# A change to a kernel

A Trainium2 kernel in Tile. Each change is traced through the code before it is run; then its result is given, and at the end why.

## The inputs

From the reference program:

~~~python
D_MODEL = 1024
BATCH = 1
SEQ = 256
DEPTH = 2
N_MIXERS = 2
POOL_WINDOWS = (2, 4, 8, 16)
POOL_GROUPS = len(POOL_WINDOWS)
POOL_GROUP_DIM = D_MODEL // POOL_GROUPS
N_HEADS = 16
N_KV_GROUPS = 4
HEADS_PER_GROUP = N_HEADS // N_KV_GROUPS
HEAD_DIM = D_MODEL // N_HEADS
Q_DIM = N_HEADS * HEAD_DIM
KV_DIM = N_KV_GROUPS * HEAD_DIM
N_BRANCHES = 3
IN_PROJ_DIM = Q_DIM + 2 * N_BRANCHES * KV_DIM + N_BRANCHES * N_HEADS
CMP_STRIDE = 16
CMP_BLOCK = 2 * CMP_STRIDE
CMP_HIDDEN = 2 * HEAD_DIM
SEL_BLOCK = 64
SEL_TOP_N = 16
WINDOW = 512
Q_BLOCK = 64
FORCE_BONUS = 1.0e3
NEG_INF = -1.0e30
ROPE_THETA = 10000.0
ATTN_SCALE = HEAD_DIM ** -0.5
D_FF = 2816
N_EXPERTS = 8
TOP_K = 2
D_FF_EXPERT = 3584
LN_EPS = 1e-5
ALPHA = (2 * DEPTH) ** 0.25
BETA = (8 * DEPTH) ** -0.25
kernel_name = "hybrid_pool_nsa_moe_deepnorm"
_drawn_inputs = setup_inputs
def setup_inputs(seed: int = 0) -> dict:
    key = jax.random.key(seed)
    keys = iter(jax.random.split(key, 32))
    nrm = lambda shape, s: jax.random.normal(next(keys), shape, jnp.float32) * s
    na = (DEPTH + 1) // 2
    nb = DEPTH // 2
    return {
        "x": nrm((BATCH, SEQ, D_MODEL), 1.0),
        "ln_g": 1.0 + nrm((DEPTH, 2, D_MODEL), 0.05),
        "ln_b": nrm((DEPTH, 2, D_MODEL), 0.02),
        "pool_w": nrm((na, POOL_GROUPS, POOL_GROUP_DIM, POOL_GROUP_DIM), BETA * POOL_GROUP_DIM ** -0.5),
        "pool_scale": 1.0 + nrm((na, D_MODEL), 0.1),
        "nsa_w_in": nrm((nb, D_MODEL, IN_PROJ_DIM), D_MODEL ** -0.5),
        "nsa_pe_k": nrm((nb, CMP_BLOCK, HEAD_DIM), 0.1),
        "nsa_w1_k": nrm((nb, CMP_BLOCK * HEAD_DIM, CMP_HIDDEN), (CMP_BLOCK * HEAD_DIM) ** -0.5),
        "nsa_w2_k": nrm((nb, CMP_HIDDEN, HEAD_DIM), CMP_HIDDEN ** -0.5),
        "nsa_pe_v": nrm((nb, CMP_BLOCK, HEAD_DIM), 0.1),
        "nsa_w1_v": nrm((nb, CMP_BLOCK * HEAD_DIM, CMP_HIDDEN), (CMP_BLOCK * HEAD_DIM) ** -0.5),
        "nsa_w2_v": nrm((nb, CMP_HIDDEN, HEAD_DIM), CMP_HIDDEN ** -0.5),
        "nsa_w_out": nrm((nb, Q_DIM, D_MODEL), BETA * Q_DIM ** -0.5),
        "ffn_w_gu": nrm((na, D_MODEL, 2 * D_FF), D_MODEL ** -0.5),
        "ffn_w_down": nrm((na, D_FF, D_MODEL), BETA * D_FF ** -0.5),
        "moe_router": nrm((nb, D_MODEL, N_EXPERTS), D_MODEL ** -0.5),
        "moe_w_gu": nrm((nb, N_EXPERTS, D_MODEL, 2 * D_FF_EXPERT), D_MODEL ** -0.5),
        "moe_w_down": nrm((nb, N_EXPERTS, D_FF_EXPERT, D_MODEL), BETA * D_FF_EXPERT ** -0.5),
    }
def setup_inputs(seed=0):
    import zlib
    import numpy as np
    out = dict(_drawn_inputs(seed))
    spreads = {}
    factors = {'nsa_pe_k': 23.788, 'nsa_pe_v': 4.115}
    for name, (base, spread) in spreads.items():
        noise = np.random.default_rng([zlib.crc32(name.encode()), seed]).standard_normal(out[name].shape)
        drawn = base * np.exp(spread * noise) if base else spread * noise
        out[name] = __import__('jax').numpy.asarray(drawn.astype(out[name].dtype))
    for name, factor in factors.items():
        out[name] = (out[name] * factor).astype(out[name].dtype)
    return out
~~~

## The kernel

This version passes the check below. Parts that the changes do not touch are left out, as marked.

~~~python
import math
from contextlib import ExitStack
import numpy as np
import concourse.bass as bass
import concourse.tile as tile
from concourse import mybir
from concourse._compat import with_exitstack
F32 = mybir.dt.float32
F32R = mybir.dt.float32r
BF16 = mybir.dt.bfloat16
I32 = mybir.dt.int32
U32 = mybir.dt.uint32
AF = mybir.ActivationFunctionType
ALU = mybir.AluOpType
AX = mybir.AxisListType
P = 128
T = 256
D = 1024
KC = 8
# ... lines 20 to 25 left out
HD = 64
NE = 8
FE = 3584
SMALL = 64
EXT = 32
CAP = SMALL + EXT
# ... lines 32 to 35 left out
BIG = 1000.0
RS = 64 / 9
_COLS = {}
def _layout():
    at = 0
    for name, n in (("ident", 128), ("iota", 128), ("iotaE", 192), ("iota8", 8), ("places", 8), ("caps", 8),
# ... lines 42 to 48 left out
def constants():
    c = np.zeros((P, _NCOL), np.float32)
    def put(name, a):
        at, n = _COLS[name]
# ... lines 53 to 56 left out
    put("ident", np.eye(P))
    put("causal", np.where(i[None, :] <= i[:, None], 0.0, NEG))
    put("upper", (i[:, None] < i[None, :]).astype(np.float32))
    put("iota", np.broadcast_to(i[None, :] - BIG, (P, P)))
    e = np.concatenate([i[:SMALL], i[SMALL:CAP], i[SMALL:CAP], i[:SMALL]])
    put("iotaE", np.broadcast_to(e[None, :] - BIG, (P, 192)))
    put("places", np.broadcast_to(np.array([0, 2, 3, 4, 5, 6, 7, 8])[None, :], (P, 8)))
    put("caps", np.broadcast_to(np.array([CAP, SMALL] * 4)[None, :], (P, 8)))
    put("iota8", np.broadcast_to(np.arange(8)[None, :], (P, 8)))
    half = HD // 2
    freqs = np.power(np.float32(10000.0), -np.arange(half, dtype=np.float32) / np.float32(half)).astype(np.float32)
    pos = np.arange(T, dtype=np.float32)
    ang = (pos[:, None] * freqs[None, :]).astype(np.float32).astype(np.float64)
    put("cos", np.cos(ang).reshape(2, P, half).transpose(1, 0, 2))
    put("sin", np.sin(ang).reshape(2, P, half).transpose(1, 0, 2))
# ... lines 72 to 77 left out
    put("anyc", valid.any(axis=1).astype(np.float32).reshape(2, P).T)
    rep = np.zeros((64, 2, 128), np.float32)
    for G in range(2):
# ... lines 81 to 87 left out
    put("bd", bd)
    t = np.arange(T)
    A = np.zeros((P, 4, T), np.float32)
    B = np.zeros((P, 4, P), np.float32)
    for g, w in enumerate(WINDOWS):
        m = ((t[None, :] - t[:, None] < w) & (t[None, :] >= t[:, None])).astype(np.float32)
        m = m / np.minimum(t + 1, w).astype(np.float32)[None, :]
        m = (m - np.eye(T, dtype=np.float32)).astype(np.float32)
        assert not m[P:, :P].any()
        A[:, g] = m[:P]
        B[:, g] = m[P:, P:]
    put("pool0", A[:, :, :P])
    put("pool1", A[:, :, P:])
    put("poolB", B)
    return c
class Units:
# ... lines 104 to 110 stand in the diff
        for _ in range(k):
            if self.at == len(self.specs):
                return
            src, n, own, name, whole = self.specs[self.at]
            i = self.at
            self.at += 1
# ... lines 117 to 124 stand in the diff
                self.high.append((raw, None, raw, n, name))
                continue
            if own is None:
                H = self.hl.tile([P, 2048], F32R, tag="wh", name=f"wh{i}")
                L = self.hl.tile([P, 2048], F32R, tag="wl", name=f"wl{i}")
            else:
                H, L = own()
            self.nc.scalar.activation(H[:, :n], raw[:, :n], AF.Copy)
            self.high.append((H, L, raw, n, name))
    def low(self, k=1, pool=False):
        for _ in range(k):
            if not self.high:
                return
            H, L, raw, n, name = self.high.pop(0)
            if L is not None:
                eng = self.nc.gpsimd if pool else self.nc.vector
                eng.tensor_sub(L[:, :n], raw[:, :n], H[:, :n].bitcast(F32))
# ... lines 142 to 145 left out
    def ahead(self, k=1, pool=False):
        for _ in range(k):
            self.fetch()
            self.low(pool=pool)
            while self.at < len(self.specs) and self.specs[self.at][3] is not None:
# ... lines 151 to 155 left out
def hybrid_trunk(ctx: ExitStack, tc: tile.TileContext, a, out):
    nc = tc.nc
    PSUM = bass.MemoryType.PSUM
    ctx.enter_context(tc.manual_schedule())
    cp = ctx.enter_context(tc.tile_pool(name="cp", bufs=1))
    actp = ctx.enter_context(tc.tile_pool(name="actp", bufs=1))
    lnp = ctx.enter_context(tc.tile_pool(name="lnp", bufs=1))
    small = ctx.enter_context(tc.tile_pool(name="small", bufs=2))
    rp = ctx.enter_context(tc.tile_pool(name="rp", bufs=1))
    rawp = ctx.enter_context(tc.tile_pool(name="rawp", bufs=4))
    front = ctx.enter_context(ExitStack())
    nsa = ctx.enter_context(ExitStack())
    W = Units(nc, front.enter_context(tc.tile_pool(name="hlp", bufs=3)))
    W.raw = [(rawp, "raw")]
# ... lines 170 to 172 left out
    cst = front.enter_context(tc.tile_pool(name="cstp", bufs=1)).tile([P, ncst], F32, name="cst")
    def C(name, rows=P):
        at, n = _COLS[name]
        return keep[:rows, at:at + n] if at < nkeep else cst[:rows, at - nkeep:at - nkeep + n]
    ident = C("ident")
    TS = [slice(t * P, (t + 1) * P) for t in range(2)]
    NS = [slice(n * 512, (n + 1) * 512) for n in range(2)]
    def row(src, i=0):
        return bass.AP(tensor=src.tensor, offset=src.offset + i * D, ap=[[0, P], [1, D]])
    def ln_load(i, eng):
        t = lnp.tile([P, 2, D], F32, tag="ln", name=f"ln{i}")
        eng.dma_start(t[:, 0, :], row(a["ln_g"], i))
        eng.dma_start(t[:, 1, :], row(a["ln_b"], i))
        return t[:, 0, :], t[:, 1, :]
# ... lines 187 to 190 left out
    class Norm:
        def __init__(self, r, x, fs, gb, dst, i):
            self.r, self.x, self.fs, self.gb, self.dst, self.i = r, x, fs, gb, dst, i
            self.stats = small.tile([P, 2, 6], F32, tag="stats", name=f"stats{i}")
            self.mv = small.tile([P, 2], F32, tag="mv", name=f"mv{i}")
            self.rstd = None
        def half(self, h):
            r, s = self.r, NS[h]
            if self.fs is not None:
                nc.vector.scalar_tensor_tensor(r[:, s], self.x[:, s], ALPHA, self.fs[h], op0=ALU.mult, op1=ALU.add)
            nc.vector.bn_stats(self.stats[:, h, :], r[:, s])
        def centre(self, h):
            r, s = self.r, NS[h]
            nc.vector.scalar_tensor_tensor(r[:, s], r[:, s], self.mv[:, 0:1], self.gb[0][:, s], op0=ALU.subtract,
                                           op1=ALU.mult)
        def steps(self):
            i, mv = self.i, self.mv
            v = small.tile([P, 1], F32, tag="v", name=f"v{i}")
            y = [small.tile([P, 1], F32, tag=f"y{k}", name=f"y{k}_{i}") for k in range(3)]
            w = [small.tile([P, 1], F32, tag=f"w{k}", name=f"w{k}_{i}") for k in range(4)]
            self.rstd = y[2]
            r = [lambda: nc.vector.bn_aggr(mv, self.stats.rearrange("p a b -> p (a b)")),
                 lambda: nc.vector.tensor_scalar(v, mv[:, 1:2], EPS, RS ** 6, op0=ALU.add, op1=ALU.mult),
                 lambda: nc.vector.tensor_scalar(y[0].bitcast(I32), v.bitcast(I32), -0.5, float(0x5F3759DF),
                                                 op0=ALU.mult, op1=ALU.add)]
            for k in range(2):
                def third(k=k, z=RS ** k):
                    return [lambda: nc.vector.scalar_tensor_tensor(w[2 * k], y[k], v, y[k], op0=ALU.mult, op1=ALU.mult),
                            lambda: nc.vector.scalar_tensor_tensor(w[2 * k + 1], w[2 * k], -z * 10 / 3, w[2 * k],
                                                                   op0=ALU.add, op1=ALU.mult),
                            lambda: nc.vector.scalar_tensor_tensor(y[k + 1], w[2 * k + 1], 5 * z * z, y[k],
                                                                   op0=ALU.add, op1=ALU.mult)]
                r += third()
            return r
        def scale(self, mids={}):
            for k, z in enumerate(self.steps()):
                z()
                if k in mids:
                    mids[k]()
        def final(self, h):
            s = NS[h]
            nc.vector.scalar_tensor_tensor(self.dst[:, s], self.r[:, s], self.rstd, self.gb[1][:, s], op0=ALU.mult,
                                           op1=ALU.add)
    def layer_norm(r, x, fs, gb, dst, i, after=None):
        n = Norm(r, x, fs, gb, dst, i)
        for h in range(2):
            n.half(h)
        n.scale({3: lambda: n.centre(0), 6: lambda: n.centre(1)})
        for h in range(2):
            n.final(h)
            if after is not None:
                after(h)
    def transposed(src, t, q, H, L, bank, later=False):
        for j in range(4):
            c = 4 * q + j
            nc.tensor.transpose(bank[:, j * P:(j + 1) * P], src[:, c * P:(c + 1) * P], ident)
# ... lines 247 to 256 left out
    def own(pool, *tags):
# ... lines 258 to 280 left out
    def of_expert(name, p, u, cols=None):
        def src():
            if p and p not in expert:
                expert[p] = nc.values_load(orderI[0:1, p:p + 1], engines=[mybir.EngineType.SP],
                                           skip_runtime_bounds_check_because="a permutation of 0 to 7",
                                           min_val=0, max_val=NE - 1)
# ... lines 287 to 291 left out
        for G in range(4):
# ... lines 293 to 303 left out
    with tc.tile_pool(name="psf", bufs=2, space=PSUM) as psf:
# ... lines 305 to 310 left out
        with tc.tile_pool(name="poolp", bufs=1) as pp:
# ... lines 312 to 324 left out
            gb = ln_load(0, nc.sync)
# ... lines 326 to 367 left out
        gb = ln_load(1, nc.gpsimd)
        nc.gpsimd.dma_start(cst, a["consts"][:, nkeep:_COLS["pool0"][0]])
        kp = nsa.enter_context(tc.tile_pool(name="nsak", bufs=1))
        with tc.tile_pool(name="ffnp", bufs=2) as fp:
# ... lines 372 to 437 left out
        nc.scalar.activation(small.tile([P, 1], F32, tag="v", name="table"), ident[:, :1], AF.Exp)
# ... lines 439 to 457 left out
        wp = nsa.enter_context(tc.tile_pool(name="nsaw", bufs=4, reuse_waits="tile"))
# ... lines 459 to 466 left out
        rt = lnp.tile([P, 4, 512], F32, tag="ln", name="rt")
# ... lines 468 to 571 left out
    psn = nsa.enter_context(tc.tile_pool(name="psn", bufs=1, space=PSUM, reuse_waits="tile"))
# ... lines 573 to 650 left out
        pt = bank("T", "pkcT")
# ... lines 652 to 658 left out
        for G in range(2):
            nc.tensor.matmul(pr[:, G * 64:(G + 1) * 64], rep[:, G, :], vc, start=True, stop=True)
        for G in range(2):
# ... lines 662 to 682 left out
        nc.vector.reduce_max(mx, s3, axis=AX.X)
        nc.vector.tensor_sub(s3, s3, mx[:, :, None].to_broadcast([P, 16, 16]))
        nc.scalar.activation(sc, sc, AF.Exp, scale=SCALE)
# ... lines 686 to 694 left out
        pt = bank("T", f"pct{G}")
# ... lines 696 to 705 left out
        for part in range(3):
# ... lines 707 to 717 left out
        at = slice(2 + 2 * part, 4 + 2 * part) if part else slice(0, 4)
# ... lines 719 to 749 left out
        pt = bank("T", f"pt{k}{part}")
# ... lines 751 to 769 left out
        for part in range(2):
# ... lines 771 to 826 left out
    ones = rp.tile([P, 1], F32, name="ones")
# ... lines 828 to 838 left out
        pt = bank("T", "lsum")
# ... lines 840 to 845 left out
    for part in range(3):
# ... lines 847 to 871 left out
    half = silu_part(1, ph)
# ... lines 873 to 891 left out
    gb = ln_load(2, nc.gpsimd)
# ... lines 893 to 923 left out
        W.low(1, pool=True)
    comb = rp.tile([P, 2, NE], F32, name="comb")
    slot = rp.tile([P, 2, NE], F32, name="slot")
    flag = rp.tile([P, 1], I32, name="flag")
    most = rp.tile([P, 1], F32, name="most")
    cnt = rp.tile([P, NE], F32, name="cnt")
    rank = rp.tile([P, NE], F32, name="rank")
    perm = rp.tile([P, NE, NE], F32, name="perm")
    part = rp.tile([P, 2, NE, NE], F32, name="part")
    slotP = rp.tile([P, 2, NE], F32, name="slotP")
    combP = rp.tile([P, 2, NE], F32, name="combP")
    orderI = rp.tile([P, NE], I32, name="orderI")
    m8 = rp.tile([P, 2, 8], F32, name="m8")
    i8 = rp.tile([P, 2, 8], U32, name="i8")
    fi = rp.tile([P, 2, 2], F32, name="fi")
    lo = rp.tile([P, 2, NE], F32, name="lo")
    oh = rp.tile([P, 2, 2, NE], F32, name="oh")
    sel = rp.tile([P, 2, NE], BF16, name="sel")
    w2 = rp.tile([P, 2, 2], F32, name="w2")
    x3 = actp.tile([P, 2, D], F32, tag="x1", name="x3")
    xT = kp.tile([P, KC, T], F32, tag="kTL", name="x3T")
    pl = [bank("O", f"plog{t}") for t in range(2)]
    norm = [Norm(x3[:, t, :], x2[:, t, :], [acc[t, 0], acc[t, 1]], gb, x3[:, t, :], f"2{t}") for t in range(2)]
    def router_flip(t, q):
        pt = bank("T", f"rt{t}{q}")
        for j in range(4):
            c = 4 * q + j
            nc.tensor.transpose(pt[:, j * P:(j + 1) * P], x3[:, t, c * P:(c + 1) * P], ident)
        nc.scalar.copy(xT[:, 4 * q:4 * q + 4, TS[t]], pt.rearrange("p (c n) -> p c n", n=P))
    def products(t, q):
        for c in range(4 * q, 4 * q + 4):
            nc.tensor.matmul(pl[t][:, :NE], xT[:, c, TS[t]], wgb[:, c, 0, :], start=c == 0, stop=c == KC - 1)
    def route(t):
        l = lo[:, t, :]
        return [
            lambda: nc.vector.scalar_tensor_tensor(l, lsum[:, 0, :], norm[t].mv[:, 0:1], pl[t][:, :NE],
                                                   op0=ALU.mult, op1=ALU.add),
            lambda: nc.vector.scalar_tensor_tensor(l, l, norm[t].rstd, lsum[:, 1, :], op0=ALU.mult, op1=ALU.add),
# ... lines 962 to 964 left out
            lambda: nc.vector.tensor_tensor(oh[:, t], C("iota8")[:, None, :].to_broadcast([P, 2, NE]),
                                            fi[:, t, :, None].to_broadcast([P, 2, NE]), op=ALU.is_equal),
            lambda: nc.vector.tensor_add(sel[:, t, :], oh[:, t, 0, :], oh[:, t, 1, :])]
    xsH = actp.tile([P, 2, D], F32R, tag="xTH", name="xsH")
    xsL = actp.tile([P, 2, D], F32R, tag="xTL", name="xsL")
    for n in range(2):
        for u in range(2, 4):
            wout(u, 0, n)
        norm[0].half(n)
# ... lines 974 to 976 left out
    norm[0].scale({3: lambda: norm[0].centre(0), 6: lambda: norm[0].centre(1)})
    wout(3, 1, 0)
    norm[1].half(0)
# ... lines 980 to 983 left out
    for h in range(2):
        norm[0].final(h)
        nc.scalar.activation(xsH[:, 0, NS[h]], x3[:, 0, NS[h]], AF.Copy)
# ... lines 987 to 990 left out
    norm[1].half(1)
# ... lines 992 to 995 left out
    for _ in range(8):
        nc.tensor.matmul(idle[:, :256], ident, keep[:, :256], start=True, stop=True)
    norm[1].scale({3: lambda: norm[1].centre(0), 6: lambda: norm[1].centre(1)})
    def halves(h):
        norm[1].final(h)
        nc.scalar.activation(xsH[:, 1, NS[h]], x3[:, 1, NS[h]], AF.Copy)
# ... lines 1002 to 1012 left out
    nc.vector.scalar_tensor_tensor(slot.rearrange("p t e -> p (t e)"), sel.rearrange("p t e -> p (t e)"), -BIG,
                                   pr[:, 0:16], op0=ALU.mult, op1=ALU.add)
    nc.vector.tensor_copy(cnt, pr[:, 16:24])
    W.low(1, pool=True)
    nsa.close()
    front.close()
    ps = ctx.enter_context(tc.tile_pool(name="ps", bufs=2, space=PSUM, reuse_waits="tile"))
    def psum(tag, name):
        return ps.tile([P, 512], F32, tag=tag, name=name, bufs={"A": 4, "B": 2, "C": 2}[tag])
    experts = ctx.enter_context(ExitStack())
    def pool(name, n=1):
        return experts.enter_context(tc.tile_pool(name=name, bufs=n, reuse_waits="tile"))
    mh = [pool(f"mrawh{k}") for k in range(6)]
    dp, m1, m1x, m1b, m1c, mp, m2 = [pool(name, n) for name, n in (
        ("moed", 1), ("mraw1", 1), ("mraw1x", 1), ("mraw1b", 2), ("mraw1c", 2), ("moep", 1), ("mraw2", 3))]
    def r(pool, n=1, tag="raw"):
        return [(pool, tag)] * n
    W.once = r(m1) + r(m1b, 2) + r(m2, 3) + [(mh[k], "raw") for k in (2, 5, 1, 4, 0, 3)] + r(m1c, 2) + r(m1x) + [(actp, "x")] + \
# ... lines 1031 to 1036 stand in the diff
            if p + 1 < NE:
                of = slotP[:, t, p + 1:p + 2] if p else slot[:, t, 0:1]
                nc.vector.tensor_scalar(dd[:, t, :192], C("iotaE"), of, None, op0=ALU.is_equal)
            if p:
                nc.vector.tensor_scalar(dd[:, t, 192:].rearrange("p (k s) -> p k s", k=2),
                                        C("iota")[:, None, :SMALL].to_broadcast([P, 2, SMALL]), slotP[:, t, p:p + 1],
                                        None, op0=ALU.is_equal)
        return dd
    def gather(p, dd, xe, cs, tag="C"):
        pt = psum(tag, f"ga{p}{cs[0]}")
        lo, hi = (96, 192) if p == 0 else (96, 256) if p + 1 < NE else (192, 256)
        n = hi - lo
        for j, c in enumerate(cs):
            for z, xs in enumerate((xsH, xsL)):
                for t in range(2):
                    nc.tensor.matmul(pt[:, j * n:(j + 1) * n], xs[:, t, c * P:(c + 1) * P], dd[:, t, lo:hi],
                                     start=t + z == 0, stop=t + z == 2)
        v = pt[:, :len(cs) * n].rearrange("p (c n) -> p c n", n=n)
        at = slice(cs[0], cs[-1] + 1)
        if p + 1 < NE:
            nc.scalar.activation(xe[0][:, at, :], v[:, :, :CAP], AF.Copy)
        if p:
            nc.vector.tensor_copy(xe[1][:, at, :], v[:, :, n - SMALL:])
    def slots(p):
        return [mp.tile([P, KC, n], F32, tag=f"xe{n}", name=f"xe{n}_{p}") for n in (CAP, SMALL)]
# ... lines 1062 to 1068 stand in the diff
                for t in range(2):
                    i = k - ks[0]
                    nc.tensor.transpose(pt[:, (2 * i + t) * P:(2 * i + t + 1) * P].bitcast(F32R),
                                        dd[:, t, (0, 64, 192)[k]:(128, 192, 320)[k]], identR)
            n = 2 * P * len(ks)
            nc.scalar.activation(dt_.rearrange("p k t n -> p (k t n)")[:, 2 * P * ks[0]:2 * P * ks[0] + n], pt[:, :n],
                                 AF.Copy)
        return dt_
    dd = onehot(0)
    xe = slots(0)
    for h in range(2):
        for t in range(2):
            nc.vector.tensor_sub(xsL[:, t, NS[h]], x3[:, t, NS[h]], xsH[:, t, NS[h]].bitcast(F32))
        gather(0, dd, xe, range(4 * h, 4 * h + 4))
    yacc = x3
    nc.vector.tensor_sub(w2[:, :, 1], m8[:, :, 1], m8[:, :, 0])
    nc.scalar.activation(w2[:, :, 1], w2[:, :, 1], AF.Exp)
    def weights():
        nc.vector.tensor_scalar(w2[:, :, 0], w2[:, :, 1], 1.0, None, op0=ALU.add)
        nc.vector.reciprocal(w2[:, :, 0], w2[:, :, 0])
        nc.vector.tensor_mul(w2[:, :, 1], w2[:, :, 1], w2[:, :, 0])
        for t in range(2):
            nc.vector.tensor_scalar(comb[:, t, :], oh[:, t, 0, :], w2[:, t, 0:1], None, op0=ALU.mult)
            nc.vector.scalar_tensor_tensor(comb[:, t, :], oh[:, t, 1, :], w2[:, t, 1:2], comb[:, t, :],
                                           op0=ALU.mult, op1=ALU.add)
    def order():
        key = part[:, 0, 0, :]
        nc.vector.scalar_tensor_tensor(key, cnt, 8.0, C("iota8"), op0=ALU.mult, op1=ALU.add)
        nc.vector.memset(key[:, 0:1], -1.0)
        nc.vector.tensor_tensor(perm, key[:, None, :].to_broadcast([P, NE, NE]),
                                key[:, :, None].to_broadcast([P, NE, NE]), op=ALU.is_lt)
        nc.vector.reduce_sum(rank, perm, axis=AX.X)
        nc.vector.tensor_scalar(key, rank, 5.0, -7.0, op0=ALU.is_ge, op1=ALU.mult)
        nc.vector.scalar_tensor_tensor(rank, rank, 2.0, key, op0=ALU.mult, op1=ALU.add)
        nc.vector.tensor_tensor(perm, rank[:, None, :].to_broadcast([P, NE, NE]),
                                C("places")[:, :, None].to_broadcast([P, NE, NE]), op=ALU.is_equal)
        nc.vector.tensor_mul(part[:, 0], perm, C("iota8")[:, None, :].to_broadcast([P, NE, NE]))
        nc.vector.reduce_sum(rank, part[:, 0], axis=AX.X)
        nc.vector.tensor_copy(orderI, rank)
    def placed():
        for src, dst in ((slot, slotP), (comb, combP)):
            for t in range(2):
                nc.vector.tensor_mul(part[:, t], perm, src[:, t, None, :].to_broadcast([P, NE, NE]))
            nc.vector.reduce_sum(dst.rearrange("p t e -> p (t e)"), part.rearrange("p t k e -> p (t k) e"), axis=AX.X)
        nc.vector.tensor_mul(part[:, 0], perm, cnt[:, None, :].to_broadcast([P, NE, NE]))
        nc.vector.reduce_sum(rank, part[:, 0], axis=AX.X)
        nc.vector.tensor_sub(rank, rank, C("caps"))
        nc.vector.reduce_max(most, rank, axis=AX.X)
        nc.vector.tensor_scalar(flag, most, 0.0, None, op0=ALU.max)
    def table():
        nc.scalar.activation(small.tile([P, 1], F32, tag="v", name="table2"), ident[:, :1], AF.Silu)
    nxt = {}
    def scaled():
        for t in range(2):
            nc.scalar.mul(yacc[:, t, :], x3[:, t, :], ALPHA)
    fill = [table, weights, order, placed, scaled]
    def step():
        W.ahead()
        if fill:
            fill.pop(0)()
    def runs(p, i, each, n, main, rest):
        ws = [W.take()[0] for _ in range(len(each) // n)]
        for part_ in (main,) if p % 2 else (rest, main) if i % 2 else (main, rest):
            for k, (c, at) in enumerate(each):
                part_(ws[k // n], c, at)
    def gate_up_e(p, G, xe):
        nb, nu = (2, 8) if G < 3 else (1, 4)
        pa = [psum("A", f"m{p}{G}{b}") for b in range(nb)]
        px = None if p % 2 else psum("A", f"m{p}{G}x")
        def main(w, c, at):
            xs = xe[1][:, c, :] if p % 2 else xe[0][:, c, EXT:]
            for b in range(nb):
                for g in range(2):
                    i = (nb + b if g == 0 else b) * 512 + at
                    nc.tensor.matmul(pa[b][g * SMALL:(g + 1) * SMALL, :], xs, w[:, i:i + 512],
                                     start=c == 0, stop=c == KC - 1)
        def rest(w, c, at):
# ... lines 1146 to 1151 left out
        for u in range(0, nu, k):
            runs(p, u // k, [(c, at) for v in range(u, u + k) for c, at in
                             [(v * (8 // nu) + i, i * 1024) for i in range(8 // nu)]], 8 // nu, main, rest)
# ... lines 1155 to 1157 left out
        h = mp.tile([P, 1024], F32, tag="h", name=f"h{p}{G}")
        for b in range(nb):
            s = h[:SMALL, b * 512:(b + 1) * 512]
            nc.scalar.activation(s, pa[b][SMALL:, :], AF.Silu)
            nc.vector.tensor_mul(s, s, pa[b][:SMALL, :])
        if px is not None:
            s = h[SMALL:, :256 * nb]
            nc.scalar.activation(s, px[:SMALL, :256 * nb], AF.Silu)
            nc.vector.tensor_mul(s, s, px[SMALL:, :256 * nb])
        step()
        return h
    def flip_e(p, G, h):
        nj = 8 if G < 3 else 4
        hT = mp.tile([P, 8, CAP], F32, tag="hT", name=f"hT{p}{G}", bufs=2)
        pt = psum("C", f"fl{p}{G}")
        for j in range(nj):
            nc.tensor.transpose(pt[:, j * SMALL:(j + 1) * SMALL], h[:SMALL, j * P:(j + 1) * P], ident[:SMALL, :SMALL])
        nc.scalar.copy(hT[:, :nj, EXT:], pt[:, :nj * SMALL].rearrange("p (c n) -> p c n", n=SMALL))
        if p % 2 == 0:
            pt = psum("C", f"fx{p}{G}")
            for j in range(nj // 2):
                nc.tensor.transpose(pt[:, j * SMALL:(j + 1) * SMALL], h[SMALL:, j * P:(j + 1) * P],
                                    ident[SMALL:, SMALL:])
            nc.vector.tensor_copy(hT[:, :nj, :EXT].rearrange("p (b j) n -> p j b n", b=2),
                                  pt[:, :nj * EXT].rearrange("p (j b n) -> p j b n", b=2, n=EXT))
        return hT
    def down_e(p, G, hT, pd):
        last = p == NE - 1 and G == 3
        def main(w, j, at):
            for n in range(2):
                nc.tensor.matmul(pd[0][n * SMALL:(n + 1) * SMALL, :], hT[:, j, EXT:], w[:, at + n * 512:at + (n + 1) * 512],
                                 start=G == 0 and j == 0, stop=G == 3 and j == 3)
        def rest(w, j, at):
            for n in range(2):
                k = 2 * (1 - n) + j % 2
                nc.tensor.matmul(pd[1][k * EXT:(k + 1) * EXT, :], hT[:, j, :EXT], w[:, at + n * 512:at + (n + 1) * 512],
                                 start=G == 0 and j < 2, stop=G == 3 and j > 1)
        if last:
# ... lines 1196 to 1199 left out
        for i, each in enumerate(groups):
            n = min(2, len(each))
            runs(p, i, each, n, main, rest)
            for _ in range(len(each) // n):
                step()
    def combine(p, pd, dt_):
        y = actp.tile([P, 2, 2, 512], F32R, tag="x", name=f"y{p}")
        if p % 2:
            froms = [(slice(0, P), 0, pd[0])]
        else:
            lower, upper = slice(0, SMALL), slice(SMALL, P)
            froms = [(lower, 0, pd[0]), (upper, 0, pd[1]), (lower, 1, pd[1]), (upper, 1, pd[0])]
        for r, n, b in froms:
            nc.scalar.activation(y[r, 0, n, :], b[r, :], AF.Copy)
            nc.vector.tensor_sub(y[r, 1, n, :], b[r, :], y[r, 0, n, :].bitcast(F32))
        def piece(t, ns):
            pts = [psum("C", f"cb{p}{t}{n}") for n in ns]
            for z in range(2):
                for n, pt in zip(ns, pts):
                    if p % 2:
                        r = slice(n * SMALL, (n + 1) * SMALL)
                        nc.tensor.matmul(pt, dt_[r, 2, t, :], y[r, z, 0, :], start=z == 0, stop=z == 1)
                    else:
                        nc.tensor.matmul(pt, dt_[:, n, t, :], y[:, z, n, :], start=z == 0, stop=z == 1)
            for n, pt in zip(ns, pts):
# ... lines 1225 to 1234 stand in the diff
                    nxt["dd"] = onehot(p + 1)
                fill.append(prepare)
            if turn and G == 3:
                nxt["xe"] = slots(p + 1)
                for cs in (range(3), range(3, 6), range(6, 8)):
                    fill.append(lambda cs=cs, p=p: gather(p + 1, nxt["dd"], nxt["xe"], cs, "A"))
            hT = {}
            if (p, G) == (NE - 1, 3):
                fill += [lambda: None, lambda p=p, G=G, h=h, hT=hT: hT.update(z=flip_e(p, G, h))]
            more = late() if late is not None else []
# ... lines 1245 to 1251 stand in the diff
            elif (p, G) != (NE - 1, 3):
                hT["z"] = flip_e(p, G, h)
            if more:
                fill += [lambda: None] + more
            if G == 0:
                pd = [psum("B", f"pd{p}{n}") for n in range(1 if p % 2 else 2)]
            def late(p=p, G=G, hT=hT, pd=pd, dt_=dt_):
                down_e(p, G, hT["z"], pd)
# ... lines 1260 to 1291 stand in the diff
                xe = op_.tile([P, KC, P], F32, tag="xe", name=f"oxe{e}{first}")
                pt = psum("C", f"odt{e}{first}")
                for t in range(2):
                    nc.vector.tensor_scalar(dd[:, t, :], C("iota"), float(first),
                                            slotP[:, t, e:e + 1], op0=ALU.add, op1=ALU.is_equal)
                    nc.tensor.transpose(pt[:, t * P:(t + 1) * P].bitcast(F32R), dd[:, t, :], identR)
                nc.vector.tensor_copy(dt_.rearrange("p t n -> p (t n)"), pt[:, :2 * P])
                for q in range(2):
                    pt = psum("C", f"oga{e}{first}{q}")
                    for j in range(4):
                        c = 4 * q + j
                        for t in range(2):
                            for z, xs in enumerate((xsH, xsL)):
                                nc.tensor.matmul(pt[:, j * P:(j + 1) * P], xs[:, t, c * P:(c + 1) * P], dd[:, t, :],
                                                 start=t == 0 and z == 0, stop=t == 1 and z == 1)
                    nc.vector.tensor_copy(xe[:, 4 * q:4 * q + 4, :], pt.rearrange("p (c n) -> p c n", n=P))
                pd = [psum("B", f"opd{e}{first}{n}") for n in range(2)]
                for G in range(4):
                    nb, nu = (2, 8) if G < 3 else (1, 4)
                    pa = [psum("A", f"om{e}{first}{G}{b}") for b in range(2 * nb)]
                    for u in range(nu):
                        w = oraw.tile([P, 2048], F32, tag="raw", name=f"ow{e}{first}{G}{u}")
# ... lines 1314 to 1319 left out
                    h = op_.tile([P, 1024], F32, tag="h", name=f"oh{e}{first}{G}")
                    hT = op_.tile([P, 8, P], F32, tag="hT", name=f"ohT{e}{G}")
# ... lines 1322 to 1324 left out
                    for q in range(nb):
                        pt = psum("C", f"ofl{e}{first}{G}{q}")
                        for j in range(4):
                            nc.tensor.transpose(pt[:, j * P:(j + 1) * P],
                                                h[:, (4 * q + j) * P:(4 * q + j + 1) * P], ident)
                        nc.vector.tensor_copy(hT[:, 4 * q:4 * q + 4, :], pt.rearrange("p (c n) -> p c n", n=P))
                    for u in range(2 * nb):
                        w = oraw.tile([P, 2048], F32, tag="raw", name=f"owd{e}{first}{G}{u}")
                        nc.sync.dma_start(w, of_expert("moe_dn", e, 4 * G + u)())
                        for k in range(2):
                            j = 2 * u + k
                            for n in range(2):
                                nc.tensor.matmul(pd[n], hT[:, j, :], w[:, k * 1024 + n * 512:k * 1024 + (n + 1) * 512],
                                                 start=G == 0 and j == 0, stop=G == 3 and j == 3)
                y = op_.tile([P, D], F32, tag="y", name=f"oy{e}{first}")
                for n in range(2):
                    nc.vector.tensor_copy(y[:, n * 512:(n + 1) * 512], pd[n])
                for t in range(2):
                    for n in range(2):
                        s = slice(n * 512, (n + 1) * 512)
                        pt = psum("C", f"ocb{e}{first}{t}{n}")
# ... lines 1346 to 1369 stand in the diff
    d["consts"] = constants()
    def put(name, v):
        d[name] = np.ascontiguousarray(v)
    put("x", g["x"].reshape(2, P, D).transpose(1, 0, 2))
    put("pool_w", g["pool_w"][0].reshape(4, 2, P, 256).transpose(2, 0, 1, 3).reshape(P, 2048))
    put("ffn_gu", g["ffn_w_gu"][0].reshape(KC, P, 2, NFC, P).transpose(3, 1, 0, 2, 4).reshape(NFC, P, 2048))
    put("ffn_dn", g["ffn_w_down"][0].reshape(NFC // 2, 2, P, D).transpose(0, 2, 1, 3).reshape(NFC // 2, P, 2048))
    w = g["nsa_w_in"][0]
    put("nsa_in", w[:, :2560].reshape(KC, P, 10, 256).transpose(2, 1, 0, 3).reshape(10, P, 2048))
    put("nsa_gate", w[:, 2560:].reshape(KC, P, 48).transpose(1, 0, 2).reshape(P, 384))
    put("nsa_w1", np.stack([g[n][0].reshape(16, P, P).transpose(1, 0, 2).reshape(P, 2048)
                            for n in ("nsa_w1_k", "nsa_w1_v")]))
    put("nsa_cmp", np.stack([np.concatenate([g[f"nsa_pe_{z}"][0].reshape(16, P).T, g[f"nsa_w2_{z}"][0]], axis=1)
                             for z in "kv"], axis=1))
    put("nsa_out", g["nsa_w_out"][0].reshape(4, 2, P, D).transpose(0, 2, 1, 3).reshape(4, P, 2048))
    put("ln_col", np.stack([g[n][1, 0].reshape(KC, P).T for n in ("ln_g", "ln_b")], axis=1))
    put("moe_router", g["moe_router"][0].reshape(KC, P, NE).transpose(1, 0, 2).reshape(P, KC * NE))
    w = g["moe_w_gu"][0].reshape(NE, KC, P, 2, FE)
    m = np.empty((NE, 28, P, 2048), np.float32)
    for G in range(3):
# ... lines 1390 to 1392 left out
    put("moe_dn", g["moe_w_down"][0].reshape(NE, 14, 2, P, D).transpose(0, 1, 3, 2, 4).reshape(NE, 14, P, 2048))
    return d
def kernel(**inputs):
# ... lines 1396 to 1402 left out
    out = nc.dram_tensor("out_0_dram", (T, D), F32, kind="ExternalOutput").ap()
# ... lines 1404 to 1406 left out
    return r.results[0]["out_0_dram"].reshape(1, T, D)
~~~

## The check

Each version is built for the chip and then run in the instruction-level simulator with its race detector on. The run must end, and the outputs must be finite and agree with the reference within bounds. A version can fail by a data race, a semaphore race, a deadlock, NaN or inf, wrong values, a read of memory that it has not written, or a refusal by the build. The simulator fills memory that was never written with NaN and refuses most reads of bytes that still belong to an earlier tile. Tile gives a tile its slot at its first write; tiles of one tag take their slots in the order in which the code first writes them, while other ready work may be reordered; a deadlock over slots is found when the kernel is built.

## Change 1, to the kernel above

~~~diff
--- before.py
+++ after.py
@@ -104,7 +104,7 @@
     def __init__(self, nc, hl):
         self.nc, self.hl = nc, hl
         self.specs, self.high, self.ready, self.kept, self.at = [], [], [], {}, 0
-        self.once, self.raw, self.base = [], [], 0
+        self.once, self.raw, self.base, self.last = [], [], 0, 1 << 30
     def add(self, src, n=2048, own=None, name=None, whole=False):
         self.specs.append((src, n, own, name, whole))
     def fetch(self, k=1):
@@ -117,8 +117,13 @@
             k = i - self.base
             if k < len(self.once):
                 pool, tag = self.once[k]
+            elif i < self.last:
+                pool, tag = self.raw[(k - len(self.once)) % len(self.raw)]
             else:
-                pool, tag = self.raw[(k - len(self.once)) % len(self.raw)]
+                r = self.raw
+                k = (self.last - self.base - len(self.once)) % len(r)
+                rest = [z for z in r[k:] + r[:k] if z[1] != "ln"]
+                pool, tag = rest[(i - self.last) % len(rest)]
             raw = pool.tile([P, 2048], F32, tag=tag, name=f"raw{i}")
             self.nc.sync.dma_start(raw[:, :n], src() if callable(src) else src)
             if whole:
@@ -1031,6 +1036,7 @@
         r(lnp, tag="ln") + r(rawp, 4)
     W.raw = [z for z in W.once if z[1] != "x"]
     W.base = W.at
+    W.last = len(W.specs) - 34
     def onehot(p):
         dd = dp.tile([P, ncst], F32R, tag="moed", name=f"dd{p}")[:, :640].rearrange("p (t s) -> p t s", t=2)
         for t in range(2):
@@ -1062,7 +1068,7 @@
     def back(p, dd):
         dt_ = mp.tile([P, 3, 2, P], F32R, tag="dt", name=f"dt{p}", bufs=2)
         for ks in ((0, 1), (2,)):
-            if ks == (2,) if p == 0 else ks != (2,) and p + 1 == NE:
+            if ks == (2,) and p == 0:
                 continue
             pt = psum("C", f"dt{p}{ks[0]}")
             for k in ks:
@@ -1225,10 +1231,73 @@
                 nc.vector.scalar_tensor_tensor(yacc[:, t, NS[n]], pt, (combP if p else comb)[:, t, p:p + 1],
                                                yacc[:, t, NS[n]], op0=ALU.mult, op1=ALU.add)
         return [lambda t=t, ns=ns: piece(t, ns) for t in range(2) for ns in (((0, 1),) if p % 2 else ((0,), (1,)))]
+    end = {}
+    rowsP = rp.tile([P, 2, 2], F32, name="rowsP")
+    place = rp.tile([P, 1], F32, name="place")
+    idx = rp.tile([P, 1], I32, name="idx")
+    wslot = rp.tile([P, 1], F32, name="wslot")
+    def rows_in():
+        end["gb"] = t = lnp.tile([P, 2, D], F32, tag="ln", name="ln3")
+        for z, name in enumerate(("ln_g", "ln_b")):
+            nc.gpsimd.dma_start(t[0:1, z, :], bass.AP(tensor=a[name].tensor, offset=a[name].offset + 3 * D,
+                                                      ap=[[D, 1], [1, D]]))
+    def tokens():
+        t = mp.tile([P, 1024], F32, tag="h", name="own")[:, :P]
+        nc.vector.tensor_mul(t, ident, C("iota"))
+        nc.vector.reduce_sum(place, t, axis=AX.X)
+        for t in range(2):
+            nc.vector.tensor_scalar(rowsP[:, t, 0:1], place, 2.0, 256.0 * t, op0=ALU.mult, op1=ALU.add)
+            nc.vector.tensor_copy(rowsP[:, t, 1:2], combP[:, t, NE - 1:NE])
+        nc.vector.tensor_scalar(place, place, SMALL - BIG, 2 * BIG, op0=ALU.is_ge, op1=ALU.add)
+    def by_slot():
+        dd = nxt["dd"].bitcast(F32)[:, :, 192:]
+        pt = psum("C", "idx")
+        for t in range(2):
+            nc.tensor.matmul(pt[:, 0:2], dd[:, t, :], rowsP[:, t, :], start=t == 0, stop=t == 1)
+        nc.vector.tensor_add(place, place, pt[:, 0:1])
+        nc.vector.tensor_copy(idx, place)
+        nc.vector.tensor_copy(wslot, pt[:, 1:2])
+        pt = psum("C", "yg")
+        for t in range(2):
+            for n in range(2):
+                nc.tensor.matmul(pt[n * SMALL:(n + 1) * SMALL, :], dd[:, t, :SMALL], yacc[:, t, NS[n]],
+                                 start=t == 0, stop=t == 1)
+        end["yg"] = mp.tile([P, 3 * P * 2], F32, tag="xe96", name="yg")[:, :512]
+        nc.scalar.copy(end["yg"], pt)
+    def spread(z):
+        for n in range(2):
+            pt = psum("C", f"gb{z}{n}")
+            nc.tensor.matmul(pt, ones[0:1].to_broadcast([1, P]), end["gb"][0:1, z, NS[n]], start=True, stop=True)
+            nc.scalar.copy(end["gb"][:, z, NS[n]], pt)
+        h = end["gb", z] = mp.tile([P, 512], F32, tag="dt", name=f"half{z}", bufs=2)
+        for n in range(2):
+            r = slice(n * SMALL, (n + 1) * SMALL)
+            nc.scalar.copy(h[r], end["gb"][r, z, NS[n]])
+    def norms(part):
+        if part == 0:
+            if "out" not in end:
+                end["out"] = actp.tile([P, 2, D], F32, tag="x", name="outT")
+            end["n"] = [Norm(yacc[:, t, :], None, None, None, end["out"][:, t, :], f"3{t}") for t in range(2)]
+            for z in end["n"]:
+                z.half(0)
+                z.half(1)
+        elif part == 1:
+            end["n"][0].scale(dict(enumerate(end["n"][1].steps())))
+        else:
+            z, o = end["n"][part - 2], end["out"][:, part - 2, :]
+            for s in NS:
+                nc.vector.scalar_tensor_tensor(o[:, s], yacc[:, part - 2, s], z.mv[:, 0:1], end["gb"][:, 0, s],
+                                               op0=ALU.subtract, op1=ALU.mult)
+                nc.vector.scalar_tensor_tensor(o[:, s], o[:, s], z.rstd, end["gb"][:, 1, s], op0=ALU.mult, op1=ALU.add)
+    def left():
+        end["left"] = nc.values_load(flag[0:1, 0:1], min_val=0, max_val=T)
     late = None
     for p in range(NE):
         for G in range(4):
             turn = p % 2 == 0 and p + 1 < NE
+            if (p, G) == (NE - 1, 2):
+                fill += [rows_in, left, tokens, by_slot, lambda: spread(0), lambda: spread(1)]
+                fill += [lambda k=k: norms(k) for k in range(4)]
             h = gate_up_e(p, G, xe)
             if turn and G == 2:
                 def prepare(p=p):
@@ -1245,7 +1314,7 @@
             while fill and p + G:
                 fill.pop(0)()
             if turn and G == 3:
-                nxt["dt"] = back(p + 1, nxt["dd"])
+                nxt["dt"] = back(p + 1, nxt["dd"]) if p + 2 < NE else None
             if (p, G) == (0, 0):
                 dt_ = back(0, dd)
                 fill.append(lambda p=p, G=G, h=h, hT=hT: hT.update(z=flip_e(p, G, h)))
@@ -1260,32 +1329,50 @@
                 return combine(p, pd, dt_) if G == 3 and p + 1 < NE else []
         if turn:
             xe, dt_ = nxt["xe"], nxt["dt"]
-    gb = ln_load(3, nc.sync)
     late()
-    last = [Norm(yacc[:, t, :], None, None, None, yacc[:, t, :], f"3{t}") for t in range(2)]
-    y = actp.tile([P, 2, D], F32, tag="x", name="ylast")
-    nc.scalar.copy(y[:, 0, :512], pd[0])
-    for t in range(2):
-        for n in range(2):
-            pt = psum("A", f"cb{NE - 1}{t}{n}")
-            r = slice(n * SMALL, (n + 1) * SMALL)
-            nc.tensor.matmul(pt, dt_[r, 2, t, :].bitcast(F32), y[r, 0, :512], start=True, stop=True)
-            if t and not n:
-                nc.scalar.mul(y[:, 1, NS[n]], pt, combP[:, t, NE - 1:NE])
-                nc.gpsimd.tensor_add(yacc[:, t, NS[n]], yacc[:, t, NS[n]], y[:, 1, NS[n]])
-            else:
-                nc.vector.scalar_tensor_tensor(yacc[:, t, NS[n]], pt, combP[:, t, NE - 1:NE], yacc[:, t, NS[n]],
-                                               op0=ALU.mult, op1=ALU.add)
-                last[t].half(n)
-    last[1].half(0)
+    nc.sync.dma_start(out.rearrange("(t p) d -> p t d", t=2), end["out"])
+    fin = mp.tile([P, 512], F32, tag="hT", name="fin", bufs=2)
+    own = Norm(fin, None, None, None, None, "40")
+    nc.vector.scalar_tensor_tensor(fin, pd[0], wslot, end["yg"], op0=ALU.mult, op1=ALU.add)
+    nc.vector.bn_stats(own.stats[:, 0, :], fin)
+    pt = psum("A", "other")
+    for n in range(2):
+        nc.tensor.matmul(pt[n * SMALL:(n + 1) * SMALL, :6], ident[:, (1 - n) * SMALL:(2 - n) * SMALL],
+                         own.stats[:, 0, :], start=True, stop=True)
+    nc.vector.tensor_copy(own.stats[:, 1, :], pt[:, :6])
+    def centred():
+        nc.vector.scalar_tensor_tensor(fin, fin, own.mv[:, 0:1], end["gb", 0], op0=ALU.subtract, op1=ALU.mult)
+    own.scale({8: centred})
+    res = end["out"][:, 0, :512]
+    nc.vector.scalar_tensor_tensor(res, fin, own.rstd, end["gb", 1], op0=ALU.mult, op1=ALU.add)
+    nc.gpsimd.indirect_dma_start(out.rearrange("t (n d) -> (t n) d", n=2),
+                                 bass.IndirectOffsetOnAxis(ap=idx[:, 0:1], axis=0), res, None,
+                                 bounds_check=2 * T - 1, oob_is_err=False)
     experts.close()
-    most_reg = nc.values_load(flag[0:1, 0:1], min_val=0, max_val=T)
-    with tc.If(most_reg > 0):
+    with tc.If(end["left"] > 0):
         with tc.tile_pool(name="ovp", bufs=1) as op_, tc.tile_pool(name="oraw", bufs=4) as oraw:
             combO = op_.tile([P, 2, NE], F32, name="combO")
             nc.vector.tensor_copy(combO[:, :, 0:1], comb[:, :, 0:1])
             nc.vector.tensor_copy(combO[:, :, 1:], combP[:, :, 1:])
             nc.vector.tensor_copy(slotP[:, :, 0:1], slot[:, :, 0:1])
+            y = op_.tile([P, 512], F32, name="ylast")
+            nc.scalar.copy(y, pd[0])
+            dd = op_.tile([P, 2, P], F32, tag="ddl", name="ddl")
+            dt_ = op_.tile([P, 2, P], F32, tag="dt", name="dtl")
+            pt = psum("C", "dtl")
+            for t in range(2):
+                nc.vector.tensor_scalar(dd[:, t, :].rearrange("p (k s) -> p k s", k=2),
+                                        C("iota")[:, None, :SMALL].to_broadcast([P, 2, SMALL]), slotP[:, t, NE - 1:NE],
+                                        None, op0=ALU.is_equal)
+                nc.tensor.transpose(pt[:, t * P:(t + 1) * P], dd[:, t, :], ident)
+            nc.vector.tensor_copy(dt_.rearrange("p t n -> p (t n)"), pt[:, :2 * P])
+            for t in range(2):
+                for n in range(2):
+                    pt = psum("C", f"cbl{t}{n}")
+                    r = slice(n * SMALL, (n + 1) * SMALL)
+                    nc.tensor.matmul(pt, dt_[r, t, :], y[r, :], start=True, stop=True)
+                    nc.vector.scalar_tensor_tensor(yacc[:, t, NS[n]], pt, combP[:, t, NE - 1:NE], yacc[:, t, NS[n]],
+                                                   op0=ALU.mult, op1=ALU.add)
             for e, first in [(e, f) for e in range(NE) for f in ((SMALL,) if e % 2 else (CAP, CAP + P))]:
                 dd = op_.tile([P, 2, P], F32R, tag="dd", name=f"odd{e}{first}")
                 dt_ = op_.tile([P, 2, P], F32, tag="dt", name=f"odt{e}{first}")
@@ -1346,24 +1433,9 @@
                         nc.tensor.matmul(pt, dt_[:, t, :], y[:, s], start=True, stop=True)
                         nc.vector.scalar_tensor_tensor(yacc[:, t, s], pt, combO[:, t, e:e + 1], yacc[:, t, s],
                                                        op0=ALU.mult, op1=ALU.add)
-                for t in range(2):
-                    for n in range(2):
-                        last[t].half(n)
-    for n in last:
-        n.gb = gb
-    last[0].scale(dict(enumerate(last[1].steps())))
-    minus = small.tile([P, 1], F32, tag="v", name="minus")
-    nc.vector.scalar_tensor_tensor(minus, last[0].mv[:, 0:1], -1.0, last[0].rstd, op0=ALU.mult, op1=ALU.mult)
-    for h, s in enumerate(NS):
-        nc.scalar.activation(yacc[:, 0, s], yacc[:, 0, s], AF.Identity, bias=minus, scale=last[0].rstd)
-        nc.gpsimd.tensor_mul(yacc[:, 0, s], yacc[:, 0, s], gb[0][:, s])
-    for h in range(2):
-        last[1].centre(h)
-        last[1].final(h)
-        nc.sync.dma_start(out[TS[1], NS[h]], yacc[:, 1, NS[h]])
-    for h, s in enumerate(NS):
-        nc.vector.tensor_add(yacc[:, 0, s], yacc[:, 0, s], gb[1][:, s])
-        nc.sync.dma_start(out[TS[0], s], yacc[:, 0, s])
+        for k in (0, 1, 2, 3):
+            norms(k)
+        nc.sync.dma_start(out.rearrange("(t p) d -> p t d", t=2), end["out"])
 def layout(inputs):
     g = {k: np.ascontiguousarray(v) for k, v in inputs.items()}
     d = {"ln_g": g["ln_g"], "ln_b": g["ln_b"], "pool_scale": g["pool_scale"]}
~~~

### Trace

1. Hunks in order.
- `Units.__init__`, `fetch`: from index `last` on, weights rotate over the raw ring without tag "ln".
- `W.last = len(W.specs) - 34`.
- `back`: skip rule simplified; `back(7)` is no longer called.
- New `rp` tiles `rowsP`, `place`, `idx`, `wslot`. New helpers use tags "ln", "h", "xe96", "dt", "x" and PSUM tag "C". They are queued in `fill` at (7,2).
- Tail: a full store of `out`, `fin` (tag "hT"), PSUM "A" tile `other`, an indirect scatter into `out`.
- `If`: reads `pd[0]` (PSUM tag "B"), combines expert 7, reruns `norms`, stores again. The old final norm and its four stores go.

2. Is the "ln" slot free for `ln3`? An expert before the last has 28 + 14 = 42 units. At the start of (7,2) the unconsumed units number 8 + 4 gate/up and 4 + 4 + 3 down, 23 in all. The last weight in "ln" has an index below len−34, so its readers were already emitted. `W.once` has 21 entries and `W.raw` has 20, so the tail ring has 19. The prefetch depth is set in lines left out, so 19 cannot be tested against it.

3. Is `yacc` complete when `by_slot` and `norms` read it? `late()` at (7,0) returns the pieces of `combine(6)`. They enter `fill` and are drained by `while fill and p + G` in (7,1) at the latest. At (7,2) `yacc` holds `ALPHA·x3` plus positions 0 to 6. `Norm` with `fs=None` only reads it.

4. Borrowed SBUF tags.
- "h": `own` is the third item in `fill`, and `flip_e(7,1)` has already read `h71`. The step count before `h72` is written lies in lines left out.
- "xe96": `yg` is 768·4 = 3072 B = 8·96·4 B. `gather(7)` never writes `xe[0]`, and the older tile ends with p=6.
- "dt" (2 slots): `dt3` and `dt5` end with `combine(4)` and `combine(6)`, so `half0` and `half1` both fit.
- "x": `y6` is finished by step 3, so `outT` takes the slot.
- "hT": `fin` follows `hT72` and `hT73`, and `late()` has read both.

5. Index arithmetic. `ident·iota` summed along the row gives `place` = p − 1000. Then `rowsP[:, t, 0]` = 2p − 2000 + 256t, and `place` becomes (p ≥ 64) + 2000. `onehot(7)` writes `dd[:, t, 192:320]` as two copies of 64 slots, under `if p:`. Token t=1, p=5 (token 133) in slot 3 gives partition 3: 2000 + 10 − 2000 + 256 = 266 = 2·133. Partition 67 gives 267. Token 255 reaches 511. An empty slot gives 2000 or 2001, above `bounds_check=2 * T - 1` = 511, with `oob_is_err=False`. Valid indices are unique, which the Trainium skill ("DMA: Bandwidth & Descriptors") requires of a scatter.

6. PSUM groups and operands. In `yg` the groups n=0 and n=1 interleave in one bank, on partitions 0–63 and 64–127. The Trainium skill ("PSUM — Partial Sum Buffer") states that a first matmul clears bits only on the quadrants it writes, so they stay independent. `other` has the same shape and hands partition m the statistics of m±64. `tensor_add(place, place, pt[:, 0:1])` and the op that forms `fin` each have one PSUM input. GpSimd only issues DMAs here. The write of `ones` is in lines left out.

7. Unwritten bytes? `rows_in` fills partition 0 of both rows. `spread` reads `[0:1, z, NS[n]]` and then writes all 128 partitions. `half{z}` is filled by two 64-partition copies. `own.stats[:, 0]` comes from `bn_stats` and `[:, 1]` from the copy, both before `bn_aggr`. Empty slots have `fin` = 0 and variance `EPS`, which stays finite. `steps()` has 9 entries, so key 8 fires `centred`.

8. Two DMAs write `out`: the SP store and the GpSimd scatter. That skill page on DMA says only the completion semaphore orders them. `res = end["out"][:, 0, :512]` is part of the first store's source. The VectorE write to `res` must await that store's completion, and the scatter reads `res`, so the pair is chained. The third store follows `norms(2)`, which overwrites `res` after the scatter. The removed stores carried no wait that anything later needs.

9. Values when the `If` is taken. Expert 7's first 64 slots are added to `yacc`, the overflow loop starts at `SMALL` for odd e, and all rows are normalised and stored again. The `small` tags of norm "40" have no reader after `res`. The arithmetic holds.

10. PSUM tag "B" has `bufs` 2. p=6 used `pd60` and `pd61`, and p=7 takes one slot for `pd70`. Before the change its last reader, `nc.scalar.copy(y[:, 0, :512], pd[0])`, stood ahead of the `If`, so both slots were free on entry. Now `nc.scalar.copy(y, pd[0])` stands inside the `If`, so `pd70` enters the block holding a slot. The block then runs `pd = [psum("B", ...) for n in range(2)]`. For e=0, first=96, G=0, j=0 the matmuls write `opd0960` and then `opd0961`. Both accumulate until G=3, j=3 and are read only after that, so two slots are needed at once.

11. Can `pd70` give up its slot in time? Its release depends on all its accessors, one of which is conditional. Tile schedules an `If` as one unit that does not interleave with outside instructions. `pd70` was first written outside and must also be freed when the branch is skipped, which puts its release behind the block. Then `opd0960` gets the free slot and `opd0961` waits for `pd70`. That release waits for the block's end, and the block cannot end without `opd0961`. `opd0960` is freed only after the later matmuls. No printed line copies `pd[0]` out ahead of the `If` or adds a third "B" slot. The Trainium skill does not say where Tile places such a release; a release inside the block would open the cycle.

12. Weighing. Indices, values, first writes (but for that of `ones`) and the DRAM order close on printed lines. The 19-slot ring and the "h" slot rest on omitted lines, and a clash over the "h" slot would also show as a slot deadlock. The one fault traced in printed code is the "B" count: one slot held into the `If`, two needed inside. It does not depend on the inputs and would be met at build time, before simulation. The forecast is a deadlock over PSUM slots, with a pass as the next most likely result.

Verdict before the run: it deadlocks (chance of passing: 38 in 100).

### Result

The version deadlocked.

~~~text
DeadlockException: Deadlock detected!
Tile opd0961_8070 (needed by I-8144, InstMatmult from kernel.py::1424) is waiting for a slot of tag 'B' of pool 'ps' (bufs=2); all of that tag's slots are held by opd0960_8069, pd70_7577.
Tile ow09610_8169 (needed by I-8170, InstDMACopy from kernel.py::1401) is waiting for a slot of tag 'raw' of pool 'oraw' (bufs=4); all of that tag's slots are held by owd09600_8141, owd09601_8147, owd09602_8153, owd09603_8159.
If the tiles on a line above must be live at the same time, raise bufs= for their tag or give some of them another tag.
  line 1476, in kernel: with tile.TileContext(nc) as tc:
~~~

## Trying a fix

Steps 10 to 12 found this fault: pd70_7577, which the conditional copy inside the `If` reads, and opd0960_8069 fill both "B" slots while opd0961_8070 waits. The full oraw ring (owd09600 to owd09603), which blocks ow09610, follows from it. The copy must precede the If.

~~~diff
--- before.py
+++ after.py
@@ -1349,4 +1349,6 @@
                                  bass.IndirectOffsetOnAxis(ap=idx[:, 0:1], axis=0), res, None,
                                  bounds_check=2 * T - 1, oob_is_err=False)
+    y = end["out"][:, 1, :512]
+    nc.scalar.copy(y, pd[0])
     experts.close()
     with tc.If(end["left"] > 0):
@@ -1356,6 +1358,4 @@
             nc.vector.tensor_copy(combO[:, :, 1:], combP[:, :, 1:])
             nc.vector.tensor_copy(slotP[:, :, 0:1], slot[:, :, 0:1])
-            y = op_.tile([P, 512], F32, name="ylast")
-            nc.scalar.copy(y, pd[0])
             dd = op_.tile([P, 2, P], F32, tag="ddl", name="ddl")
             dt_ = op_.tile([P, 2, P], F32, tag="dt", name="dtl")
~~~

With its last reader outside the If, pd70 frees its slot, leaving two for opd0960 and opd0961. The copy needs no new space: it waits for the full store, avoids res, and is read before norms(3) overwrites it. All four "A" slots are free too. The remaining risk is a fault that the build stop hid, such as a race between the store and the scatter on out, or one in left-out lines. A pass is likely. Chance of passing: 82 in 100.

The patched version passed the check.

The run confirms that the slot deadlock is gone and that no hidden fault stops the check; the patched version was not run on a chip. The patch cures the fault. It gives up the conditional copy: `nc.scalar.copy(y, pd[0])` now also runs when the branch is skipped, and waits for the full store's read of `end["out"]`. A tile of `rawp`, which stays open past `experts.close()`, might also serve; no run tested it.

## Why change 1 failed

The deciding rule comes from the message: a tile first written outside a `tc.If` and read inside it kept its slot while the block's tiles asked for theirs. Likely its release comes only after the block. Before the change, `nc.scalar.copy(y[:, 0, :512], pd[0])` stood ahead of the `If`, so the overflow loop found both "B" slots free.

On a chip. The build stops while the instructions are being ordered, so no program exists and nothing reaches a chip.

The trace in hindsight. The forecast of a deadlock was right. Steps 10 and 12 decided it by counting one "B" slot held into the `If` against two needed inside. Step 11 rested partly on a guess about where Tile places the release; the message confirms only that `pd70` held its slot at the block's matmul. Steps 2, 4 and 6 left the 19-slot ring, the "h" slot and the write of `ones` to left-out lines. The patched version keeps those lines unchanged and passes, which settles these doubts for the check. The trace named no second fault and did not foresee the consequent "raw" wait.

To carry over. When a tile is written outside a `tc.If` block and read inside it, the safe count takes it as holding its slot through the block. Add it to the block's own simultaneously live tiles of that tag and compare the sum with `bufs`.
